# A change to a kernel

A Trainium2 kernel in raw Bass. Each change is traced through the code before it is run; then its result is given, and at the end why.

## The inputs

From the reference program:

~~~python
D_MODEL = 2048
BATCH = 1
SEQ = 256
DEPTH = 1
ATT_HEADS = 16
ATT_KV_HEADS = 2
HEAD_DIM = 64
ATT_WIDTH = ATT_HEADS * HEAD_DIM
KV_WIDTH = ATT_KV_HEADS * HEAD_DIM
GROUP = ATT_HEADS // ATT_KV_HEADS
WINDOW = 128
BLOCK = 128
ROT_DIM = HEAD_DIM // 4
ROPE_THETA = 500000.0
HG_HEADS = 8
HG_EXPAND = 128
HG_HEAD_V = 128
HG_F_WIDTH = HG_HEADS * HG_EXPAND
HG_V_WIDTH = HG_HEADS * HG_HEAD_V
CHUNK = 64
N_LB = DEPTH + 1
FFN_HIDDEN = ((8 * D_MODEL // 3 + 255) // 256) * 256
N_MOD = 6
IN_COLS = ATT_WIDTH + 2 * KV_WIDTH + 2 * HG_F_WIDTH + 2 * HG_V_WIDTH + 2 * D_MODEL
EPS = 1e-6
PLE_DIM = 256
ATT_HEAD_DIM = 64
ATT_WIDTH_2 = D_MODEL // 2
ATT_HEADS_2 = ATT_WIDTH_2 // ATT_HEAD_DIM
BAND_CHUNKS = 9
MAX_REL_DIST = 256
GLA_HEADS = 4
GLA_WIDTH = D_MODEL // 2
GLA_DV = GLA_WIDTH // GLA_HEADS
GLA_KEY_WIDTH = GLA_WIDTH // 2
GLA_DK = GLA_KEY_WIDTH // GLA_HEADS
GLA_GATE_RANK = 16
GLA_GATE_TAU = 16.0
MIX_WIDTH = ATT_WIDTH_2 + GLA_WIDTH
D_FF = 5632
CONV_WIDTH = 3
def setup_inputs(seed=0):
    out = dict(first_inputs(seed))
    for name, value in second_inputs(seed + 1).items():
        if name != "x":
            out[name + "_2"] = value
    return out
def setup_inputs(seed=0):
    import zlib
    import numpy as np
    out = dict(_drawn_inputs(seed))
    spreads = {}
    factors = {'attn_sinks': 2.68,
     'hg_lower_bounds': 3.502,
     'gla_norm_w_2': 3.563,
     'b_ffn_conv_2': 4.668,
     'norm_ple_w_2': 27.221,
     'att_rel_bias_2': 3.854}
    for name, (base, spread) in spreads.items():
        noise = np.random.default_rng([zlib.crc32(name.encode()), seed]).standard_normal(out[name].shape)
        drawn = base * np.exp(spread * noise) if base else spread * noise
        out[name] = __import__('jax').numpy.asarray(drawn.astype(out[name].dtype))
    for name, factor in factors.items():
        out[name] = (out[name] * factor).astype(out[name].dtype)
    return out
~~~

## The kernel

This version passes the check below. Parts that the changes do not touch are left out, as marked.

~~~python
from contextlib import ExitStack, contextmanager
import numpy as np
import concourse.bass as bass
from concourse import mybir
from concourse.alu_op_type import AluOpType as ALU
ACT = mybir.ActivationFunctionType
AX_X = mybir.AxisListType.X
F32 = mybir.dt.float32
F32R = mybir.dt.float32r
I32 = mybir.dt.int32
P = 128
TOK = 256
TT = TOK // P
D = 2048
KD = D // P
COLS = 512
KU = 4
EPS = 1e-6
ATT_H, KV_H, HD = 16, 2, 64
ATT_W, KV_W = ATT_H * HD, KV_H * HD
HG_H, HG_D = 8, 128
HG_W = HG_H * HG_D
CHUNK = 64
FFN = 5632
ROT_HALF = HD // 8
# ... lines 26 to 36 left out
RANK = 16
TAU = 16.0
PLE = 256
# ... lines 40 to 48 left out
INV_FREQ = np.float32(ROPE_THETA) ** (-np.arange(0, 2 * ROT_HALF, 2, dtype=np.float32)
# ... lines 50 to 53 left out
FFN_PARTS = [(0, 6), (6, 5)]
class Phase:
    def __init__(self, plan, iters, groups, mod=None):
        self.iters, self.groups = iters, groups
        self.halves, self.units, self.end, self.items = [], [], [], []
# ... lines 59 to 66 left out
        for g, (kt, cols) in enumerate(groups):
# ... lines 68 to 100 left out
        plan.fill = [a + iters * b for a, b in zip(plan.fill, per)]
        self.q0, self.qper = list(plan.q), [0, 0]
        self.pair, self.use = [], []
# ... lines 104 to 107 left out
        plan.q = [a + iters * b for a, b in zip(plan.q, self.qper)]
# ... lines 109 to 113 left out
        after = self.split_turn
        if idx + 1 < len(self.halves):
            after = self.split_at[self.halves[idx + 1][1]] + self.halves[idx + 1][2]
        full = 16 * (self.fill0[j % 4] + i * self.per[j % 4] + self.occ[j] + 1)
# ... lines 118 to 138 left out
    def done(self, i, g):
        g_, j, h, _ = self.halves[self.end[g] - 1]
        return 4 + self.split0 + i * self.split_turn + self.split_at[j] + h + 1
# ... lines 142 to 144 left out
    def freed(self, i, g):
        return self.free(i, g) + 1
class Plan:
    def __init__(self):
        self.n, self.split, self.fill, self.q, self.mod_units = 0, 0, [0] * 4, [0, 0], 0
        full = (KD, COLS)
# ... lines 151 to 159 left out
        self.mix_out2 = Phase(self, D // COLS // 2, [full, full])
        self.up2, self.down2 = [], []
# ... lines 162 to 169 stand in the diff
        for g in range(len(phase.groups)):
            if r == 0 and g == first - 1:
# ... lines 172 to 201 left out
def turns(eng, n):
    if n == 1:
        yield 0
    else:
        with eng.Fori(0, n) as i:
            yield i
def build_program(nc, a, out):
    plan = Plan()
    bank0 = bank_bases(plan)
    with ExitStack() as ctx:
        def sb(name, shape, dt=F32):
            return ctx.enter_context(nc.sbuf_tensor(name, shape, dt))
        sems = {}
        def sem(name):
            if name not in sems:
                sems[name] = ctx.enter_context(nc.semaphore(name))
            return sems[name]
        x = sb("x", [P, TT, D])
        tokbuf = sb("tokbuf", [P, TT, D])
        h_hi = sb("h_hi", [P, KD, TOK], F32R)
        h_lo = sb("h_lo", [P, KD, TOK], F32R)
# ... lines 223 to 227 left out
        tmp = sb("tmp", [P, 2, 2, TOK])
        ident = sb("ident", [P, P])
        ones = sb("ones", [P, P])
        cols = sb("cols", [P, P])
        mod_cols = sb("mod_cols", [P, 96])
        a_cols = sb("a_cols", [P, 2, KD])
# ... lines 234 to 236 left out
        level_mask = sb("level_mask", [P, len(LEVELS), P])
        causal = sb("causal", [P, P])
# ... lines 239 to 248 stand in the diff
        lb = sb("lb", [P, 6, HG_H])
        mx = sb("mx", [P, 2, 4, TT, 4])
        nmx = sb("nmx", [P, 2, 4, TT, 4])
        rsum = sb("rsum", [P, 2, 4, TT, 4])
        esink = sb("esink", [P, 4, TT, 4])
        den = sb("den", [P, 2, 4, TT, 4])
# ... lines 255 to 261 stand in the diff
        def place(name, kb, shape, dt=F32):
            size = 4
            for n in shape[1:]:
                size *= n
            assert kb * 1024 + size <= ARENA_KB * 1024, name
            return nc.alloc_sbuf_tensor_at(name, shape, dt, offset=ARENA0 + int(kb * 1024))
# ... lines 268 to 272 left out
        ada_acc = place("ada_acc", 32, [P, 2, COLS])
# ... lines 274 to 279 stand in the diff
        logf = place("logf", 16, [P, HG_H, TOK])
# ... lines 281 to 293 left out
        a_hi = place("a_hi", 0, [P, KD, TOK], F32R)
        a_lo = place("a_lo", 16, [P, KD, TOK], F32R)
# ... lines 296 to 300 left out
        hid_hi = place("hid_hi", 0, [P, 24, TOK], F32R)
        hid_lo = place("hid_lo", 24, [P, 24, TOK], F32R)
        act_g = place("act_g", 48, [P, 4, TOK])
        act_u = place("act_u", 52, [P, 4, TOK])
        hid = place("hid", 56, [P, 4, TOK])
# ... lines 306 to 312 left out
        kg = place("kg", 56, [P, GLA_H, TOK])
# ... lines 314 to 319 stand in the diff
        k_end = place("k_end", 12, [P, GLA_H, TOK])
# ... lines 321 to 325 left out
        p_hi = place("p_hi", 2, [P, PLE // P, TOK], F32R)
        p_lo = place("p_lo", 4, [P, PLE // P, TOK], F32R)
# ... lines 328 to 330 left out
        bank = ctx.enter_context(nc.psum_tensor("bank", [P, 4, COLS], F32))
        raw_full = [sem(f"raw_full{n}") for n in range(4)]
        split_hi, split_lo, w_used = sem("split_hi"), sem("split_lo"), sem("w_used")
        psum_free = [sem("psum_free0"), sem("psum_free1")]
        bank_full = [sem(f"bank_full{n}") for n in range(4)]
        bank_free = [sem(f"bank_free{n}") for n in range(4)]
# ... lines 337 to 350 left out
        def filled(name, b, k=0):
            return bank0[name][b] + k + 1
        def emptied(name, b, k=0):
            return fill(name, b, k) + 1
# ... lines 355 to 463 left out
        def load_phase(sp, ph, source):
            with turns(sp, ph.iters) as i:
                for j, (g, k0, nk, ncol) in enumerate(ph.units):
                    if g == "mod":
                        load_mod(sp, ph, i, j, k0)
                        continue
                    sp.wait_ge(split_lo, 2 * ph.unit_number(i, j) + 2)
                    if ph.iters > 1:
                        sp.sem_inc(sem("slot_seen"), 1)
                    sp.dma_start(raw[:, j % 4, 0:nk, 0:ncol], source(i, g, k0, nk, ncol)
                                 ).then_inc(raw_full[j % 4], 16)
        def split_w_hi(act, ph, i, first, last):
            for idx in range(first, last):
                m, slot, inc, _, rs, h, full, ncol = ph.half(i, idx)
                act.wait_ge(raw_full[rs], full)
                act.wait_ge(w_used, m + 1)
                nc.scalar.activation(w_hi[:, slot, :, 0:ncol], raw[:, rs, 2 * h:2 * h + 2, 0:ncol],
                                     ACT.Copy).then_inc(split_hi, inc)
        def split_w_lo(dve, ph, i, first, last):
            for idx in range(first, last):
                m, slot, _, _, rs, h, full, ncol = ph.half(i, idx)
                for kind, turn, n, number, inc in ph.vector_items(i, idx):
                    if kind == "mod":
                        add_mod(dve, ph, turn, n, number, inc)
                        continue
                    dve.wait_ge(split_hi, m + 1)
                    nc.vector.tensor_tensor(w_lo[:, slot, :, 0:ncol],
                                            raw[:, rs, 2 * h:2 * h + 2, 0:ncol],
                                            w_hi[:, slot, :, 0:ncol].bitcast(F32),
                                            ALU.subtract).then_inc(split_lo, inc)
        def span(ph, g, final=False):
            first = (ph.end[g - 1] if g else 0) + 4
            last = ph.end[g] + 4
# ... lines 497 to 509 stand in the diff
                    last = idx == stop - 1 and kk == 1
                    wh, wl = w_hi[:, slot, kk, :], w_lo[:, slot, kk, :]
                    if not transposed:
                        for t in range(TT):
                            o = ps[:, t, 0:ncol]
                            xh, xl = hi[:, k, t * P:(t + 1) * P], lo[:, k, t * P:(t + 1) * P]
                            pe.matmul(o, xh, wh[:, 0:ncol], start=first, stop=False,
                                      skip_group_check=True)
                            pe.matmul(o, xh, wl[:, 0:ncol], start=False, stop=False,
                                      skip_group_check=True)
                            mm = pe.matmul(o, xl, wh[:, 0:ncol], start=False, stop=last,
                                           skip_group_check=True)
                    else:
                        for f in range(-(-ncol // P)):
                            n = min(P, ncol - f * P)
                            o = ps[0:n, f // 2, (f % 2) * TOK:(f % 2 + 1) * TOK]
                            fh, fl = wh[:, f * P:f * P + n], wl[:, f * P:f * P + n]
                            pe.matmul(o, fh, hi[:, k, :], start=first and f % 2 == 0, stop=False,
                                      skip_group_check=True)
                            pe.matmul(o, fh, lo[:, k, :], start=False, stop=False,
                                      skip_group_check=True)
# ... lines 531 to 586 stand in the diff
                    act.wait_ge(sem("squares"), 2 * r + t)
                nc.scalar.activation(junk[:], src[:, t, :], ACT.Square,
                                     accum_out=stats[:, r, t:t + 1]).then_inc(sem("squares"), 1)
        def rms_pool(pool, chain, r):
            pool.wait_ge(sem("squares"), 2 * (r + 1))
            chain(nc.gpsimd.tensor_scalar(stats[:, r, 2:4], stats[:, r, 0:2], 1.0 / D, EPS,
                                          ALU.mult, ALU.add))
            nc.gpsimd.tensor_tensor(stats[:, r, 2:4], stats[:, r, 2:4], minus_half[:, 0:2],
                                    ALU.pow).then_inc(sem("rms"), 1)
# ... lines 596 to 602 stand in the diff
            for t in range(TT):
                chain(nc.vector.scalar_tensor_tensor(tokbuf[:, t, :], tokbuf[:, t, :],
                                                     stats[:, r, 2 + t:3 + t], gate_row[:],
                                                     ALU.mult, ALU.mult))
                ins = nc.vector.tensor_tensor(x[:, t, :], x[:, t, :], tokbuf[:, t, :], ALU.add)
# ... lines 608 to 809 left out
        W_pg, W_pp = weights("w_ple_gate_2"), weights("w_ple_proj_2")
        def cut(w, k0, nk, c0, ncol):
            return w[:, k0:k0 + nk, bass.ds(c0, ncol)]
# ... lines 813 to 816 left out
        ROW = {}
        at = 0
        for name, n in (("c", KD), ("g_pre_mix", KD), ("g_pre_ffn", KD), ("norm_mix_w_2", KD),
                        ("norm_ffn_w_2", KD), ("norm_ple_w_2", KD), ("hg_lower_bounds", 2 * HG_H),
                        ("b_gla_gate_2", GLA_H)):
            ROW[name] = at
# ... lines 823 to 828 stand in the diff
# ... lines 829 to 839 left out
        def _(sp):
# ... lines 841 to 881 left out
            for part, (g0, n) in enumerate(FFN_PARTS):
                load_phase(sp, plan.up2[part], lambda i, g, k0, nk, ncol: cut(
# ... lines 884 to 892 stand in the diff
                sp.dma_start(o[:, t, :], tokbuf[:, t, :]).then_inc(sem("stored"), 16)
# ... lines 894 to 901 stand in the diff
# ... lines 902 to 904 left out
# ... lines 905 to 911 stand in the diff
                split_w_hi(act, ph, 0, *span(ph, g))
                act.wait_ge(w_used, ph.done(0, g))
# ... lines 914 to 962 left out
# ... lines 963 to 969 stand in the diff
                    split_w_hi(act, ph, i, *span(ph, g))
                    if g % 2 == 0:
                        act.wait_ge(w_used, ph.done(i, g))
# ... lines 973 to 979 stand in the diff
                    split_w_hi(act, ph, i, *span(ph, g))
                    act.wait_ge(w_used, ph.done(i, g))
                    nc.scalar.activation(tokbuf[:, :, bass.ds(i * 2 * COLS + g * COLS, COLS)],
                                         psum[g][:], ACT.Copy).then_inc(psum_free[g], 1)
            act.wait_ge(psum_free[1], plan.mix_out.freed(1, 1))
            act.wait_ge(psum_free[0], plan.mix_out.freed(1, 0))
            act.wait_ge(sem("mod_summed"), 12)
# ... lines 987 to 993 stand in the diff
                with turns(act, ph.iters) as i:
                    split_w_hi(act, ph, i, *span(ph, 0))
                    act.wait_ge(w_used, ph.done(i, 0))
# ... lines 997 to 1002 left out
                                         ).then_inc(sem("hid_hi"), 1)
# ... lines 1004 to 1015 left out
            act.dma_start(toep[:], bass.AP(tensor=bias_tab.tensor, offset=DIST - (P - 1),
# ... lines 1017 to 1023 stand in the diff
            for g in range(len(ph.groups)):
                split_w_hi(act, ph, 0, *span(ph, g))
                act.wait_ge(w_used, ph.done(0, g))
# ... lines 1027 to 1062 left out
            nc.scalar.activation(ebuf[1][:], lg[:], ACT.Exp, scale=-1.0).then_inc(sem("gla_exp"), 1)
# ... lines 1064 to 1077 stand in the diff
                    for g in range(2):
                        split_w_hi(act, ph, i, *span(ph, g))
                        act.wait_ge(w_used, ph.done(i, g))
                        if g == 0:
                            act.wait_ge(sem("hid_ready"), 1 + g0 + i)
# ... lines 1083 to 1091 left out
                                                 ).then_inc(sem("gelu"), 1)
                    act.wait_ge(sem("hid_ready"), 2 + g0 + i)
                    nc.scalar.activation(hid_hi[:, bass.ds(i * 4, 4), :], hid[:], ACT.Copy
                                         ).then_inc(sem("hid2_hi"), 1)
# ... lines 1096 to 1099 left out
            act.wait_ge(psum_free[1], plan.down2[1].freed(1, 1))
            act.dma_start(p_tok[:], a["p_2"].rearrange("l b (t p) c -> p (l b t) c", p=P)
                          ).then_inc(sem("p_full"), 16)
# ... lines 1103 to 1118 stand in the diff
            chain = Chain(dve, "dve_order")
            dve.sem_inc(split_lo, 8)
            dve.sem_inc(psum_free[0], 1)
            dve.sem_inc(psum_free[1], 1)
            for b in range(4):
# ... lines 1124 to 1131 stand in the diff
                dve.wait_ge(bank_full[b], filled("conv", b))
                nc.vector.tensor_copy(conv_cols[:, b, :], bank[:, b, 0:nconv]).then_inc(bank_free[b], 1)
            dve.wait_ge(bank_free[0], emptied("cols", 0))
# ... lines 1135 to 1279 left out
            for part, (g0, n) in enumerate(FFN_PARTS):
                ph = plan.up1[part]
                with turns(dve, ph.iters) as i:
                    split_w_lo(dve, ph, i, *span(ph, 0))
# ... lines 1284 to 1297 stand in the diff
                        dve.wait_ge(psum_free[g], plan.down1[0].freed(1, g))
# ... lines 1299 to 1307 left out
                        mod_dve(dve, ph, i, g)
# ... lines 1309 to 1315 stand in the diff
                if 8 <= g < 12:
# ... lines 1317 to 1361 left out
            with turns(dve, ph.iters) as i:
                for g in range(2):
                    split_w_lo(dve, ph, i, *span(ph, g))
                    dve.wait_ge(w_used, ph.done(i, g))
# ... lines 1366 to 1372 stand in the diff
                    for g in range(2):
# ... lines 1374 to 1376 left out
                        for tap, back in ((1, 1), (0, 2)):
                            for f in range(4):
                                c = bass.ds((i + g0) * 4 + g * (FFN // P) + f, 1)
                                u = psum[g][:, f // 2, (f % 2) * TOK:(f % 2 + 1) * TOK - back]
                                ins = nc.vector.scalar_tensor_tensor(
                                    dst[:, f, back:], u, conv_cols[:, tap, c], dst[:, f, back:],
                                    ALU.mult, ALU.add)
                            if tap == 1:
# ... lines 1385 to 1399 stand in the diff
                        split_w_lo(dve, ph, i, *span(ph, g))
                        dve.wait_ge(w_used, ph.done(i, g))
                        xs = x[:, :, bass.ds(i * 2 * COLS + g * COLS, COLS)]
# ... lines 1403 to 1419 stand in the diff
            for t in range(TT):
                nc.vector.scalar_tensor_tensor(tokbuf[:, t, :], x[:, t, :], stats[:, 7, 2 + t:3 + t],
                                               out_row[:], ALU.mult, ALU.mult).then_inc(sem("result"), 1)
        @block.gpsimd
# ... lines 1424 to 1429 stand in the diff
            chain(nc.gpsimd.memset(ident[:], 0.0))
# ... lines 1431 to 1434 left out
            for f in range(ROT_HALF):
                ins = nc.gpsimd.memset(invf[:, f:f + 1], float(INV_FREQ[f]))
# ... lines 1437 to 1501 left out
            with turns(pool, ph.iters) as i:
# ... lines 1503 to 1510 stand in the diff
                                    ).then_inc(sem("mirror_ready"), 1)
            pool.wait_ge(bank_free[0], emptied("attn1_v3", 0))
            nc.gpsimd.memset(scores2[:], 0.0).then_inc(sem("scores2_zero"), 1)
# ... lines 1514 to 1521 stand in the diff
            pe.sem_inc(sem("ada_summed"), 2)
# ... lines 1523 to 1535 left out
            for n, g0 in ADA:
                with turns(pe, n // 2) as i:
                    for gg in range(2):
# ... lines 1539 to 1541 left out
                        pe.wait_ge(sem("ada_read"), g + 1)
# ... lines 1543 to 1553 stand in the diff
                        pe.wait_ge(bank_free[b % 4], fill("rope", b % 4, b // 4))
                        for n in range(2):
                            for t in range(TT):
                                pair = 2 * b + n
                                mm = pe.transpose(
# ... lines 1559 to 1591 left out
            for g in (7, 8):
                pe.wait_ge(psum_free[plan.mix_in.pair[g]], plan.mix_in.freed(0, g))
# ... lines 1594 to 1636 stand in the diff
# ... lines 1637 to 1660 left out
            for g in (11, 12):
                pe.wait_ge(psum_free[ph.pair[g]], ph.freed(0, g))
# ... lines 1663 to 1696 stand in the diff
# ... lines 1697 to 1715 left out
~~~

## The check

Each version is built for the chip and then run in the instruction-level simulator with its race detector on. The run must end, and the outputs must be finite and agree with the reference within bounds. A version can fail by a data race, a semaphore race, a deadlock, NaN or inf, wrong values, a read of memory that it has not written, or a refusal by the build. The simulator fills memory that was never written with NaN and refuses most reads of bytes that still belong to an earlier tile.

## Change 1, to the kernel above

~~~diff
--- before.py
+++ after.py
@@ -162,8 +162,7 @@
         for _, n in FFN_PARTS:
             self.up2.append(Phase(self, n, [full, full]))
             self.down2.append(Phase(self, 2, [(4 * n, COLS), (4 * n, COLS)]))
-        self.ple = Phase(self, D // COLS - 1, [full, (PLE // P, COLS)])
-        self.ple_last = Phase(self, 1, [full, (PLE // P, COLS)])
+        self.ple = Phase(self, 1, [full, (PLE // P, COLS)] * (D // COLS))
 def bank_uses(plan):
     uses = [("cols", (1, 0, 0, 0)), ("conv", (1, 1, 1, 1)), ("norm0", (2, 2, 2, 2))]
     def hooks(r, phase, first):
@@ -239,10 +238,8 @@
         scan_keep = sb("scan_keep", [P, COLS])
         stats = sb("stats", [P, 8, 4])
         minus_half = sb("minus_half", [P, 16])
+        diag = sb("diag", [P, TT, P])
         trig = sb("trig", [P, 2, TT, ROT_HALF])
-        pos_i = sb("pos_i", [P, TT], I32)
-        pos_f = sb("pos_f", [P, TT])
-        invf = sb("invf", [P, ROT_HALF])
         sinks = sb("sinks", [P, ATT_H])
         hg_gain = sb("hg_gain", [P, HG_D])
         gla_gain = sb("gla_gain", [P, GLA_DV])
@@ -255,7 +252,6 @@
         rden = sb("rden", [P, 2, 4, TT, 4])
         hstat = sb("hstat", [P, 2, 2, 16])
         ends = sb("ends", [P, 2, 8, TOK // CHUNK])
-        lr_tok = sb("lr_tok", [P, TT, RANK])
         ARENA_KB = 66
         ARENA0 = nc.sbuf_usable_end // 32 * 32 - ARENA_KB * 1024
         assert nc.sbuf_base <= ARENA0, (nc.sbuf_base, ARENA0, nc.sbuf_usable_end)
@@ -274,6 +270,9 @@
         ada_b = place("ada_b", 36, [1, 2, COLS])
         conv_rows = place("conv_rows", 48, [2 * FFN // P, 4, P])
         rows = place("rows", 51, [P, P])
+        pos_i = place("pos_i", 53, [P, TT], I32)
+        pos_f = place("pos_f", 53.25, [P, TT])
+        invf = place("invf", 53.5, [P, ROT_HALF])
         rope = place("rope", 52, [P, 6, 2, TT * ROT_HALF])
         qs = place("qs", 0, [P, HG_H, TOK])
         key = place("key", 8, [P, HG_H, TOK])
@@ -314,6 +313,7 @@
         w_up_g = place("w_up_g", 60, [RANK, GLA_H * GLA_DK])
         gate_lr = place("gate_lr", 62, [RANK, TOK])
         mirror = place("mirror", 63, [P, P])
+        lr_tok = place("lr_tok", 63.5, [P, TT, RANK])
         vg = place("vg", 24, [P, TT, A2])
         lg = place("lg", 0, [P, GLA_H, TOK])
         ebuf = [place("ebuf0", 4, [P, GLA_H, TOK]), place("ebuf1", 8, [P, GLA_H, TOK])]
@@ -497,13 +497,15 @@
             if final:
                 first, last = min(first, len(ph.halves)), min(last, len(ph.halves))
             return first, last
-        def products(pe, ph, i, g, hi, lo, k_first=0, transposed=False):
+        def products(pe, ph, i, g, hi, lo, k_first=0, transposed=False, ready=None):
             ps = psum[ph.pair[g]]
             pe.wait_ge(psum_free[ph.pair[g]], ph.free(i, g))
             start, stop = (ph.end[g - 1] if g else 0), ph.end[g]
             for idx in range(start, stop):
                 _, slot, inc, m, _, _, _, ncol = ph.half(i, idx)
                 pe.wait_ge(split_lo, 8 + m + 1)
+                if ready:
+                    tile_ready(pe, ready, (k_first + ph.halves[idx][3]) // 2)
                 for kk in range(2):
                     k = k_first + ph.halves[idx][3] + kk
                     first = idx == start and kk == 0
@@ -531,56 +533,69 @@
                             mm = pe.matmul(o, fl, hi[:, k, :], start=False, stop=last,
                                            skip_group_check=True)
                 mm.then_inc(w_used, inc)
-        def transpose_pe(pe, stage, src, tiles):
+        def transpose_pe(pe, stage, src, tiles, r=None):
             for b in range(tiles // 2):
                 pe.wait_ge(bank_free[b % 4], fill(stage, b % 4, b // 4))
                 for k in range(2):
                     for t in range(TT):
-                        mm = pe.transpose(bank[:, b % 4, (2 * k + t) * P:(2 * k + t + 1) * P],
-                                          src[:, t, (2 * b + k) * P:(2 * b + k + 1) * P], ident[:])
+                        o = bank[:, b % 4, (2 * k + t) * P:(2 * k + t + 1) * P]
+                        tile = src[:, t, (2 * b + k) * P:(2 * b + k + 1) * P]
+                        if r is None:
+                            mm = pe.transpose(o, tile, ident[:])
+                        else:
+                            mm = pe.matmul(o, tile, diag[:, t, :], start=(k == 0 and t == 0),
+                                           stop=(k == 1 and t == 1), skip_group_check=True)
                 mm.then_inc(bank_full[b % 4], 1)
-        def split_act(act, stage, hi, tiles, scaled):
+        def split_act(act, stage, hi, tiles, gain=None, shift=None):
             for b in range(tiles // 2):
-                if scaled:
-                    act.wait_ge(bank_free[b % 4], emptied(stage, b % 4, b // 4))
-                    src = tmp[:, b % 2, :, :]
-                else:
-                    act.wait_ge(bank_full[b % 4], filled(stage, b % 4, b // 4))
-                    src = bank[:, b % 4, :].rearrange("p (k t) -> p k t", k=2)
-                nc.scalar.activation(hi[:, 2 * b:2 * b + 2, :], src, ACT.Copy
-                                     ).then_inc(sem(f"{stage}_hi"), 1)
+                act.wait_ge(bank_full[b % 4], filled(stage, b % 4, b // 4))
+                if gain is None:
+                    nc.scalar.activation(hi[:, 2 * b:2 * b + 2, :],
+                                         bank[:, b % 4, :].rearrange("p (k t) -> p k t", k=2),
+                                         ACT.Copy).then_inc(sem(f"{stage}_hi"), 1)
+                    continue
+                for k in range(2):
+                    f = 2 * b + k
+                    more = {"bias": shift[:, f:f + 1]} if shift is not None else {}
+                    nc.scalar.activation(hi[:, f, :], bank[:, b % 4, k * TOK:(k + 1) * TOK],
+                                         ACT.Identity, scale=gain[:, f:f + 1], **more
+                                         ).then_inc(sem(f"{stage}_hi"), 1)
         def split_dve(dve, stage, hi, lo, tiles, gain=None, shift=None):
-            def lower(b):
-                dve.wait_ge(sem(f"{stage}_hi"), b + 1)
-                src = (tmp[:, b % 2, :, :] if gain is not None
-                       else bank[:, b % 4, :].rearrange("p (k t) -> p k t", k=2))
-                ins = nc.vector.tensor_tensor(lo[:, 2 * b:2 * b + 2, :], src,
-                                              hi[:, 2 * b:2 * b + 2, :].bitcast(F32), ALU.subtract)
-                ins.then_inc(bank_free[b % 4] if gain is None else sem(f"{stage}_lo"), 1)
             for b in range(tiles // 2):
-                if gain is not None:
+                if gain is None:
+                    dve.wait_ge(sem(f"{stage}_hi"), b + 1)
+                    nc.vector.tensor_tensor(lo[:, 2 * b:2 * b + 2, :],
+                                            bank[:, b % 4, :].rearrange("p (k t) -> p k t", k=2),
+                                            hi[:, 2 * b:2 * b + 2, :].bitcast(F32), ALU.subtract
+                                            ).then_inc(bank_free[b % 4], 1)
+                    continue
+                if shift is not None:
                     dve.wait_ge(bank_full[b % 4], filled(stage, b % 4, b // 4))
                     if b >= 2:
-                        dve.wait_ge(sem(f"{stage}_lo"), b - 1)
+                        dve.wait_ge(bank_free[(b - 2) % 4], emptied(stage, (b - 2) % 4, (b - 2) // 4))
                     for k in range(2):
                         f = 2 * b + k
-                        ins = nc.vector.tensor_scalar(
+                        nc.vector.tensor_scalar(
                             tmp[:, b % 2, k, :], bank[:, b % 4, k * TOK:(k + 1) * TOK],
-                            gain[:, f:f + 1], shift[:, f:f + 1] if shift is not None else None,
-                            ALU.mult, *([ALU.add] if shift is not None else []))
-                    ins.then_inc(bank_free[b % 4], 1)
-                    if b:
-                        lower(b - 1)
-                else:
-                    lower(b)
-            if gain is not None:
-                lower(tiles // 2 - 1)
-        def split_done(pe, stage, tiles, scaled):
-            if scaled:
-                pe.wait_ge(sem(f"{stage}_lo"), tiles // 2)
-            else:
-                for b in range(min(4, tiles // 2)):
-                    pe.wait_ge(bank_free[b], emptied(stage, b, (tiles // 2 - 1 - b) // 4))
+                            gain[:, f:f + 1], shift[:, f:f + 1], ALU.mult, ALU.add
+                            ).then_inc(sem("scaled"), 1)
+                    scaled[0] += 2
+                    dve.wait_ge(sem(f"{stage}_hi"), 2 * b + 2)
+                    dve.wait_ge(sem("scaled"), scaled[0])
+                    nc.vector.tensor_tensor(lo[:, 2 * b:2 * b + 2, :], tmp[:, b % 2, :, :],
+                                            hi[:, 2 * b:2 * b + 2, :].bitcast(F32), ALU.subtract
+                                            ).then_inc(bank_free[b % 4], 1)
+                    continue
+                dve.wait_ge(sem(f"{stage}_hi"), 2 * b + 2)
+                for k in range(2):
+                    f = 2 * b + k
+                    ins = nc.vector.scalar_tensor_tensor(
+                        lo[:, f, :], bank[:, b % 4, k * TOK:(k + 1) * TOK], gain[:, f:f + 1],
+                        hi[:, f, :].bitcast(F32), ALU.mult, ALU.subtract)
+                ins.then_inc(bank_free[b % 4], 1)
+        scaled = [0]
+        def tile_ready(pe, stage, b):
+            pe.wait_ge(bank_free[b % 4], emptied(stage, b % 4, b // 4))
         def squares_act(act, r, src):
             for t in range(TT):
                 if r or t:
@@ -596,7 +611,7 @@
         def normed_dve(dve, r):
             dve.wait_ge(sem("rms"), r + 1)
             for t in range(TT):
-                nc.vector.tensor_scalar(tokbuf[:, t, :], x[:, t, :], stats[:, r, 2 + t:3 + t], None,
+                nc.vector.tensor_scalar(diag[:, t, :], ident[:], stats[:, r, 2 + t:3 + t], None,
                                         ALU.mult).then_inc(sem("normed"), 1)
         def residual_dve(dve, chain, r):
             dve.wait_ge(sem("rms"), r + 1)
@@ -823,6 +838,8 @@
             param(rows[at:at + n, :], tiles_of(a[name]))
             at += n
         N_ROWS = at
+        def gain_of(name):
+            return cols[:, ROW[name]:ROW[name] + KD]
         param(x[:, :, :], a["x"].rearrange("b (t p) d -> p (b t) d", p=P))
         N_FIRST = len(PARAMS)
         nconv = 2 * FFN // P
@@ -884,9 +901,8 @@
                     W_fu2, k0, nk, (i + g0) * COLS + g * FFN, ncol))
                 load_phase(sp, plan.down2[part], lambda i, g, k0, nk, ncol: cut(
                     W_fd2, 4 * g0 + k0, nk, i * 2 * COLS + g * COLS, ncol))
-            for ph, first in ((plan.ple, 0), (plan.ple_last, D // COLS - 1)):
-                load_phase(sp, ph, lambda i, g, k0, nk, ncol: cut(
-                    (W_pg, W_pp)[g], k0, nk, (i + first) * COLS, ncol))
+            load_phase(sp, plan.ple, lambda i, g, k0, nk, ncol: cut(
+                (W_pg, W_pp)[g % 2], k0, nk, g // 2 * COLS, ncol))
             o = out.rearrange("b (t p) d -> p (b t) d", p=P)
             for t in range(TT):
                 sp.wait_ge(sem("result"), t + 1)
@@ -894,8 +910,6 @@
             sp.wait_ge(sem("stored"), 16 * TT)
         @block.scalar
         def _(act):
-            act.sem_inc(sem("hid_hi"), 1)
-            act.sem_inc(sem("hid2_hi"), 1)
             for i in range(N_FIRST, N_ALL):
                 act.dma_start(*PARAMS[i]).then_inc(sem("params"), 16)
             act.wait_ge(sem("angles"), 1)
@@ -905,7 +919,7 @@
             nc.scalar.activation(lb[:, 3:5, :], lb[:, 1:3, :], ACT.Exp).then_inc(sem("lb_exp"), 1)
             act.wait_ge(sem("params_first"), 16 * N_FIRST)
             squares_act(act, 0, x)
-            split_act(act, "norm0", h_hi, KD, True)
+            split_act(act, "norm0", h_hi, KD, a_cols[:, 0, :], mod_cols[:, 0:KD])
             ph = plan.mix_in
             split_w_hi(act, ph, 0, 0, 4)
             for g in range(len(ph.groups)):
@@ -963,7 +977,7 @@
             act.wait_ge(sem("mod_summed"), len(plan.mix_in.sums))
             act.dma_start(gate_row[:], a["g_post_mix"][0, :].partition_broadcast(P)
                           ).then_inc(sem("mix_gain_full"), 16)
-            split_act(act, "heads0", a_hi, KD, False)
+            split_act(act, "heads0", a_hi, KD)
             ph = plan.mix_gate
             with turns(act, ph.iters) as i:
                 for g in range(4):
@@ -973,7 +987,7 @@
                         act.wait_ge(psum_free[1], ph.freed(i, g + 1) - 2)
                         nc.scalar.activation((sig_a, None, sig_b)[g][:], psum[0][:], ACT.Sigmoid
                                              ).then_inc(psum_free[0], 1)
-            split_act(act, "merged", h_hi, KD, False)
+            split_act(act, "merged", h_hi, KD)
             ph = plan.mix_out
             with turns(act, ph.iters) as i:
                 for g in range(2):
@@ -987,7 +1001,7 @@
             squares_act(act, 1, tokbuf)
             act.wait_ge(sem("x_ready"), 2)
             squares_act(act, 2, x)
-            split_act(act, "norm1", h_hi, KD, True)
+            split_act(act, "norm1", h_hi, KD, a_cols[:, 1, :], mod_cols[:, 3 * KD:4 * KD])
             for part, (g0, n) in enumerate(FFN_PARTS):
                 ph = plan.up1[part]
                 n0 = g0
@@ -1017,7 +1031,7 @@
                                            ap=[[1, P], [2 * DIST + 1, ATT_H], [1, TOK]])
                           ).then_inc(sem("toep_full"), 16)
             squares_act(act, 4, x)
-            split_act(act, "norm2", h_hi, KD, True)
+            split_act(act, "norm2", h_hi, KD, gain_of("norm_mix_w_2"))
             act.wait_ge(sem("rms"), 5)
             act.dma_start(w_up_g[:], a["w_gla_gate_up_2"][0]).then_inc(sem("w_up_g_full"), 16)
             ph = plan.mix_in2
@@ -1064,14 +1078,14 @@
             act.wait_ge(sem("gla_diff"), 1)
             nc.scalar.activation(k_end[:], k_end[:], ACT.Exp).then_inc(sem("gla_exp"), 1)
             recurrence_act(act, 1)
-            split_act(act, "heads1", h_hi, KD, False)
+            split_act(act, "heads1", h_hi, KD)
             ph = plan.mix_out2
             with turns(act, ph.iters) as i:
                 for g in range(2):
                     split_w_hi(act, ph, i, *span(ph, g))
             act.wait_ge(psum_free[1], ph.freed(1, 1))
             squares_act(act, 5, x)
-            split_act(act, "norm3", h_hi, KD, True)
+            split_act(act, "norm3", h_hi, KD, gain_of("norm_ffn_w_2"))
             for part, (g0, n) in enumerate(FFN_PARTS):
                 ph = plan.up2[part]
                 with turns(act, ph.iters) as i:
@@ -1103,16 +1117,17 @@
             act.dma_start(out_row[:], a["final_norm_w_2"].partition_broadcast(P)
                           ).then_inc(sem("out_row_full"), 16)
             squares_act(act, 6, x)
-            split_act(act, "ple", p_hi, 2, False)
-            split_act(act, "norm4", h_hi, KD, True)
-            for ph, final in ((plan.ple, False), (plan.ple_last, True)):
-                with turns(act, ph.iters) as i:
-                    split_w_hi(act, ph, i, *span(ph, 0, final))
-                    act.wait_ge(w_used, ph.done(i, 0))
-                    act.wait_ge(sem("ple_added"), i + (4 if final else 1))
+            split_act(act, "ple", p_hi, 2)
+            split_act(act, "norm4", h_hi, KD, gain_of("norm_ple_w_2"))
+            ph = plan.ple
+            for g in range(len(ph.groups)):
+                split_w_hi(act, ph, 0, *span(ph, g, True))
+                if g % 2 == 0:
+                    act.wait_ge(w_used, ph.done(0, g))
+                    if g:
+                        act.wait_ge(sem("ple_added"), g // 2)
                     nc.scalar.activation(sig_p[:], psum[0][:], ACT.Sigmoid).then_inc(psum_free[0], 1)
-                    split_w_hi(act, ph, i, *span(ph, 1, final))
-            act.wait_ge(sem("ple_added"), 5)
+            act.wait_ge(sem("ple_added"), 4)
             squares_act(act, 7, x)
         @block.vector
         def _(dve):
@@ -1124,8 +1139,6 @@
                 dve.sem_inc(bank_free[b], 1)
             dve.sem_inc(sem("ada_used"), 4)
             dve.sem_inc(sem("ada_read"), 2)
-            dve.sem_inc(sem("hid_ready"), 1)
-            dve.sem_inc(sem("ple_added"), 1)
             dve.wait_ge(bank_full[0], filled("cols", 0))
             nc.vector.tensor_copy(cols[:, 0:N_ROWS], bank[:, 0, 0:N_ROWS]).then_inc(bank_free[0], 1)
             for b in range(4):
@@ -1284,14 +1297,10 @@
                     split_w_lo(dve, ph, i, *span(ph, 1))
                     dve.wait_ge(psum_free[0], ph.freed(i, 0))
                     dve.wait_ge(w_used, ph.done(i, 1))
-                    dve.wait_ge(sem("hid_hi"), g0 + i + 1)
+                    dve.wait_ge(sem("hid_lo"), g0 + i + 1)
                     nc.vector.tensor_tensor(hid[:], act_g[:],
                                             psum[1][:].rearrange("p b (f t) -> p (b f) t", t=TOK),
                                             ALU.mult).then_inc(psum_free[1], 1)
-                    dve.wait_ge(sem("hid_hi"), g0 + i + 2)
-                    nc.vector.tensor_tensor(hid_lo[:, bass.ds(4 * i, 4), :], hid[:],
-                                            hid_hi[:, bass.ds(4 * i, 4), :].bitcast(F32), ALU.subtract
-                                            ).then_inc(sem("hid_lo"), 1)
                 ph = plan.down1[part]
                 if part == 1:
                     for g in range(2):
@@ -1309,7 +1318,7 @@
             dve.wait_ge(bank_free[3], emptied("mod_down1", 3, 1))
             residual_dve(dve, chain, 3)
             normed_dve(dve, 4)
-            split_dve(dve, "norm2", h_hi, h_lo, KD, cols[:, ROW["norm_mix_w_2"]:ROW["norm_mix_w_2"] + KD])
+            split_dve(dve, "norm2", h_hi, h_lo, KD, gain_of("norm_mix_w_2"))
             ph = plan.mix_in2
             for g in range(len(ph.groups)):
                 split_w_lo(dve, ph, 0, *span(ph, g))
@@ -1366,7 +1375,7 @@
                     xs = x[:, :, bass.ds(i * 2 * COLS + g * COLS, COLS)]
                     nc.vector.tensor_tensor(xs, xs, psum[g][:], ALU.add).then_inc(psum_free[g], 1)
             normed_dve(dve, 5)
-            split_dve(dve, "norm3", h_hi, h_lo, KD, cols[:, ROW["norm_ffn_w_2"]:ROW["norm_ffn_w_2"] + KD])
+            split_dve(dve, "norm3", h_hi, h_lo, KD, gain_of("norm_ffn_w_2"))
             for part, (g0, n) in enumerate(FFN_PARTS):
                 ph = plan.up2[part]
                 with turns(dve, ph.iters) as i:
@@ -1385,15 +1394,6 @@
                                 ins.then_inc(sem("conv_tap1"), 1)
                                 dve.wait_ge(sem("conv_tap1"), 2 * (g0 + i) + g + 1)
                         ins.then_inc(psum_free[g], 1)
-                    dve.wait_ge(psum_free[1], ph.freed(i, 1))
-                    dve.wait_ge(sem("gelu"), g0 + i + 1)
-                    dve.wait_ge(sem("hid2_hi"), g0 + i + 1)
-                    nc.vector.tensor_tensor(hid[:], act_g[:], act_u[:], ALU.mult
-                                            ).then_inc(sem("hid_ready"), 1)
-                    dve.wait_ge(sem("hid2_hi"), g0 + i + 2)
-                    nc.vector.tensor_tensor(hid_lo[:, bass.ds(4 * i, 4), :], hid[:],
-                                            hid_hi[:, bass.ds(4 * i, 4), :].bitcast(F32), ALU.subtract
-                                            ).then_inc(sem("hid2_lo"), 1)
                 ph = plan.down2[part]
                 with turns(dve, ph.iters) as i:
                     for g in range(2):
@@ -1403,17 +1403,17 @@
                         nc.vector.tensor_tensor(xs, xs, psum[g][:], ALU.add).then_inc(psum_free[g], 1)
             split_dve(dve, "ple", p_hi, p_lo, 2)
             normed_dve(dve, 6)
-            split_dve(dve, "norm4", h_hi, h_lo, KD, cols[:, ROW["norm_ple_w_2"]:ROW["norm_ple_w_2"] + KD])
-            for ph, final, i0 in ((plan.ple, False, 0), (plan.ple_last, True, D // COLS - 1)):
-                with turns(dve, ph.iters) as i:
-                    split_w_lo(dve, ph, i, *span(ph, 0, final))
-                    split_w_lo(dve, ph, i, *span(ph, 1, final))
-                    dve.wait_ge(psum_free[0], ph.freed(i, 0))
-                    dve.wait_ge(w_used, ph.done(i, 1))
+            split_dve(dve, "norm4", h_hi, h_lo, KD, gain_of("norm_ple_w_2"))
+            ph = plan.ple
+            for g in range(len(ph.groups)):
+                split_w_lo(dve, ph, 0, *span(ph, g, True))
+                if g % 2:
+                    dve.wait_ge(psum_free[0], ph.freed(0, g - 1))
+                    dve.wait_ge(w_used, ph.done(0, g))
                     nc.vector.tensor_tensor(sig_p[:], sig_p[:], psum[1][:], ALU.mult
                                             ).then_inc(psum_free[1], 1)
-                    dve.wait_ge(psum_free[1], ph.freed(i, 1))
-                    xs = x[:, :, bass.ds((i + i0) * COLS, COLS)]
+                    dve.wait_ge(psum_free[1], ph.freed(0, g))
+                    xs = x[:, :, g // 2 * COLS:(g // 2 + 1) * COLS]
                     nc.vector.tensor_tensor(xs, xs, sig_p[:], ALU.add).then_inc(sem("ple_added"), 1)
             dve.wait_ge(sem("out_row_full"), 16)
             dve.wait_ge(sem("rms"), 8)
@@ -1424,6 +1424,14 @@
         def _(pool):
             chain = Chain(pool, "pool_order")
             pool.sem_inc(sem("merged_sum"), 1)
+            pool.sem_inc(sem("hid_lo"), 1)
+            pool.sem_inc(sem("hid2_lo"), 1)
+            pool.sem_inc(sem("hid_ready"), 1)
+            def hidden_lo(pool, i, g0, name):
+                pool.wait_ge(sem(f"{name}_hi"), g0 + i + 1)
+                nc.gpsimd.tensor_tensor(hid_lo[:, bass.ds(4 * i, 4), :], hid[:],
+                                        hid_hi[:, bass.ds(4 * i, 4), :].bitcast(F32), ALU.subtract
+                                        ).then_inc(sem(f"{name}_lo"), 1)
             def keep_where(view, base, channel, pattern, fill_value, op=ALU.is_ge):
                 chain(nc.gpsimd.affine_select(out=view, in_=view, compare_op=op, fill=fill_value,
                                               base=base, pattern=pattern, channel_multiplier=channel))
@@ -1503,8 +1511,13 @@
                 pool.wait_ge(psum_free[1], ph.freed(i, 3))
                 nc.gpsimd.tensor_tensor(tokbuf[:, :, bass.ds(i * COLS, COLS)], part_a[:], part_b[:],
                                         ALU.add).then_inc(sem("merged_sum"), 1)
-            for r in range(1, 5):
-                rms_pool(pool, chain, r)
+            rms_pool(pool, chain, 1)
+            rms_pool(pool, chain, 2)
+            for part, (g0, n) in enumerate(FFN_PARTS):
+                with turns(pool, n) as i:
+                    hidden_lo(pool, i, g0, "hid")
+            rms_pool(pool, chain, 3)
+            rms_pool(pool, chain, 4)
             chain(nc.gpsimd.memset(mirror[:], 0.0))
             nc.gpsimd.affine_select(out=mirror[:], in_=mirror[:], compare_op=ALU.not_equal, fill=1.0,
                                     base=-(P - 1), pattern=[[1, P]], channel_multiplier=1
@@ -1514,8 +1527,18 @@
             for g in (9, 10):
                 pool.wait_ge(psum_free[plan.mix_in2.pair[g]], plan.mix_in2.freed(0, g))
             recurrence_pool(pool, chain, 1, gla_gain)
-            for r in range(5, 8):
-                rms_pool(pool, chain, r)
+            rms_pool(pool, chain, 5)
+            for part, (g0, n) in enumerate(FFN_PARTS):
+                ph = plan.up2[part]
+                with turns(pool, n) as i:
+                    pool.wait_ge(psum_free[1], ph.freed(i, 1))
+                    pool.wait_ge(sem("gelu"), g0 + i + 1)
+                    pool.wait_ge(sem("hid2_lo"), g0 + i + 1)
+                    nc.gpsimd.tensor_tensor(hid[:], act_g[:], act_u[:], ALU.mult
+                                            ).then_inc(sem("hid_ready"), 1)
+                    hidden_lo(pool, i, g0, "hid2")
+            rms_pool(pool, chain, 6)
+            rms_pool(pool, chain, 7)
         @block.tensor
         def _(pe):
             pe.sem_inc(w_used, 4)
@@ -1543,11 +1566,11 @@
                         sum_pe(pe, ada_acc[:, gg, :], ada_b[:, gg, :], bank[:, gg, :], False
                                ).then_inc(sem("ada_summed"), 1)
             pe.wait_ge(sem("normed"), 2)
-            transpose_pe(pe, "norm0", tokbuf, KD)
-            split_done(pe, "norm0", KD, True)
+            transpose_pe(pe, "norm0", x, KD, 0)
             ph = plan.mix_in
             for g in range(len(ph.groups)):
-                products(pe, ph, 0, g, h_hi, h_lo, transposed=3 <= g < 7)
+                products(pe, ph, 0, g, h_hi, h_lo, transposed=3 <= g < 7,
+                         ready="norm0" if g == 0 else None)
                 if g == 3:
                     pe.wait_ge(sem("roped"), 4)
                     for b in range(5):
@@ -1594,43 +1617,41 @@
             recurrence_pe(pe, 0, 3)
             pe.wait_ge(sem("heads0_ready"), 1)
             transpose_pe(pe, "heads0", tokbuf, KD)
-            split_done(pe, "heads0", KD, False)
             ph = plan.mix_gate
             with turns(pe, ph.iters) as i:
                 products(pe, ph, i, 0, h_hi, h_lo)
-                products(pe, ph, i, 1, a_hi, a_lo)
+                products(pe, ph, i, 1, a_hi, a_lo, ready="heads0")
                 products(pe, ph, i, 2, h_hi, h_lo)
-                products(pe, ph, i, 3, a_hi, a_lo, k_first=ATT_W // P)
+                products(pe, ph, i, 3, a_hi, a_lo, k_first=ATT_W // P, ready="heads0")
             pe.wait_ge(sem("merged_sum"), ph.iters + 1)
             transpose_pe(pe, "merged", tokbuf, KD)
-            split_done(pe, "merged", KD, False)
             ph = plan.mix_out
             with turns(pe, ph.iters) as i:
                 for g in range(2):
-                    products(pe, ph, i, g, h_hi, h_lo)
+                    products(pe, ph, i, g, h_hi, h_lo, ready="merged" if g == 0 else None)
                     mod_pe(pe, ph, i, g)
             pe.wait_ge(sem("normed"), 4)
-            transpose_pe(pe, "norm1", tokbuf, KD)
-            split_done(pe, "norm1", KD, True)
+            transpose_pe(pe, "norm1", x, KD, 2)
             for part, (g0, n) in enumerate(FFN_PARTS):
                 ph = plan.up1[part]
                 with turns(pe, ph.iters) as i:
                     for g in range(2):
-                        products(pe, ph, i, g, h_hi, h_lo, transposed=True)
-                pe.wait_ge(sem("hid_lo"), g0 + n)
+                        products(pe, ph, i, g, h_hi, h_lo, transposed=True,
+                                 ready="norm1" if g == 0 and part == 0 else None)
+                pe.wait_ge(sem("hid_lo"), g0 + n + 1)
                 ph = plan.down1[part]
                 with turns(pe, ph.iters) as i:
                     for g in range(2):
                         products(pe, ph, i, g, hid_hi, hid_lo)
                         mod_pe(pe, ph, i, g)
             pe.wait_ge(sem("normed"), 6)
-            transpose_pe(pe, "norm2", tokbuf, KD)
-            split_done(pe, "norm2", KD, True)
+            transpose_pe(pe, "norm2", x, KD, 4)
             ph = plan.mix_in2
             pe.wait_ge(sem("toep_full"), 16)
             pe.wait_ge(sem("mirror_ready"), 1)
             for g in range(len(ph.groups)):
-                products(pe, ph, 0, g, h_hi, h_lo, transposed=g < 4 or g in (6, 7))
+                products(pe, ph, 0, g, h_hi, h_lo, transposed=g < 4 or g in (6, 7),
+                         ready="norm2" if g == 0 else None)
                 if 8 <= g < 12:
                     values_pe(pe, 1, g - 8, pt2, va)
                 if 7 <= g < 11:
@@ -1663,34 +1684,31 @@
             recurrence_pe(pe, 1, 1)
             pe.wait_ge(sem("heads1_ready"), 1)
             transpose_pe(pe, "heads1", tokbuf, KD)
-            split_done(pe, "heads1", KD, False)
             ph = plan.mix_out2
             with turns(pe, ph.iters) as i:
                 for g in range(2):
-                    products(pe, ph, i, g, h_hi, h_lo)
+                    products(pe, ph, i, g, h_hi, h_lo, ready="heads1" if g == 0 else None)
             pe.wait_ge(sem("normed"), 8)
-            transpose_pe(pe, "norm3", tokbuf, KD)
-            split_done(pe, "norm3", KD, True)
+            transpose_pe(pe, "norm3", x, KD, 5)
             for part, (g0, n) in enumerate(FFN_PARTS):
                 ph = plan.up2[part]
                 with turns(pe, ph.iters) as i:
                     for g in range(2):
-                        products(pe, ph, i, g, h_hi, h_lo, transposed=True)
-                pe.wait_ge(sem("hid2_lo"), g0 + n)
+                        products(pe, ph, i, g, h_hi, h_lo, transposed=True,
+                                 ready="norm3" if g == 0 and part == 0 else None)
+                pe.wait_ge(sem("hid2_lo"), g0 + n + 1)
                 ph = plan.down2[part]
                 with turns(pe, ph.iters) as i:
                     for g in range(2):
                         products(pe, ph, i, g, hid_hi, hid_lo)
             pe.wait_ge(sem("p_full"), 16)
             transpose_pe(pe, "ple", p_tok, 2)
-            split_done(pe, "ple", 2, False)
+            tile_ready(pe, "ple", 0)
             pe.wait_ge(sem("normed"), 10)
-            transpose_pe(pe, "norm4", tokbuf, KD)
-            split_done(pe, "norm4", KD, True)
-            for ph in (plan.ple, plan.ple_last):
-                with turns(pe, ph.iters) as i:
-                    products(pe, ph, i, 0, h_hi, h_lo)
-                    products(pe, ph, i, 1, p_hi, p_lo)
+            transpose_pe(pe, "norm4", x, KD, 6)
+            for g in range(0, len(plan.ple.groups), 2):
+                products(pe, plan.ple, 0, g, h_hi, h_lo, ready="norm4" if g == 0 else None)
+                products(pe, plan.ple, 0, g + 1, p_hi, p_lo)
 _INS = ["x", "c", "positions", "w_ada", "b_ada", "g_pre_mix", "g_post_mix", "g_pre_ffn",
         "g_post_ffn", "w_in", "attn_sinks", "w_attn_proj", "hg_lower_bounds", "hg_norm",
         "w_hgrn_proj", "w_out", "w_ffn_in", "w_ffn_out", "p_2", "norm_mix_w_2", "w_in_2",
~~~

### Trace

1. Diff inventory, in order.
- `Plan`: `ple` and `ple_last` become one `Phase(self, 1, ...)` of 8 groups.
- SBUF: `diag` [P,2,P] added; `pos_i`, `pos_f`, `invf`, `lr_tok` move into the arena at 53, 53.25, 53.5 and 63.5 KB.
- `products`: optional `ready` wait on `bank_free`.
- `transpose_pe`: with `r`, a matmul of `x` against `diag`.
- `split_act`/`split_dve`: ACT reads `bank` with `gain`/`shift`; DVE forms `lo`; new semaphore `scaled`; `split_done` becomes `tile_ready`.
- `normed_dve`: writes `diag`. `gain_of` slices `cols`.
- Loads, ACT, DVE and PE of `ple`: unrolled, `psum[0]`, `psum[1]`, `sig_p`, `ple_added`.
- `hid_hi`, `hid2_hi` lose their seeds; `hid_lo`, `hid2_lo`, `hid_ready` are seeded by Pool; Pool forms `hid_lo` and, for layer 2, `hid`.
- PE waits: `g0 + n + 1`.

2. Normalising matmul. The stationary tile is x[token, d] and the moving operand is diag[token, token'], so the output is x[token', d] times that token's scale, as needed. `start` is true only for k=0, t=0. The Trainium skill (PSUM page) says this clears the bits of the whole bank, so the three later column ranges find clear bits and overwrite. All four ranges are disjoint. Each of the 8 uses of a norm stage gives one `bank_full`, as before.

3. Lifetime of `diag` and `x`. PE waits `normed` 2, 4, 6, 8, 10, and each `normed_dve` increments twice. `diag` for r=2 is written after `rms` 3, which follows the whole first mixer, so PE has finished with r=0. Does DVE write `x` while PE transposes it? After norm3 the next writes are in down2, behind `w_used`; after norm4 the first add is behind `ph.done(0, 1)`, which PE posts after its transposes. `ident` comes from Pool; DVE first waits `bank_full[0]` for "cols", whose PE transpose already needs `ident`. Closed.

4. Split without shift. For b=0, ACT gives `norm2_hi` 1 and 2; DVE waits 2b+2=2; b=7 waits 16 of 16. DVE computes bank*gain-hi and the second of its instructions increments `bank_free`. ACT has finished reading the bank by then. `cols` is written behind the first `bank_free[0]`, long before.

5. Split with shift. DVE waits `bank_full`, writes `tmp[:, b % 2, k]`, two `scaled` increments, then waits `scaled[0]`: 2 at b=0, 10 at b=4, 16 at b=7; norm1 continues to 32. Reuse of `tmp` at b=2 waits the emptying of bank 0, and at b=7 that of bank 1, second turn. The values are closed: hi and tmp are both x*gain+shift, up to rounding.

6. Same split, other side: ACT also waits only `bank_full`, so ACT and DVE may read one bank together. Both are reads, so neither can change the other's bytes. The Trainium skill (PSUM page) does say that two engines reading one bank and quadrant collide on silicon. Whether the race detector treats read with read as a conflict is not settled by any printed line. This stays a real risk.

7. ACT's new reads of `a_cols` and `mod_cols`. ACT is ordered behind `normed` through PE. If DVE writes these before `normed_dve`, the read is ordered. Those DVE lines are left out, so their place relative to `normed_dve` cannot be checked. Open, not a shown fault.

8. `ready`. For norm0 the half with k=0 waits bank 0, b=0; k=14 gives b=7, bank 3, turn 1. Group 0 spans all 16 tiles, so later groups need no wait. For mix_gate, group 1 takes tiles from 0 and group 3 from 8 (b from 4), each with its own waits. `bank_free` implies `lo`, which followed `hi`. Inside the loops the waited value is constant and stays met. `tile_ready(pe, "ple", 0)` covers the only pair of the 2 tiles.

9. Layer 1 hidden. Pool seeds `hid_lo` to 1. Turn 0: DVE waits 1, writes `hid`; ACT copies, `hid_hi` 1; Pool waits 1, subtracts, `hid_lo` 2. Turn 3: DVE waits 4, which is the seed plus three finished turns, so both readers of `hid` are done. Part 0 ends at 7 and PE waits 0+6+1=7; part 1 ends at 12 and PE waits 6+5+1=12. Does Pool overwrite `hid_lo` of part 0 while down1 reads it? Pool follows `hid_hi`, which follows the new `hid`, which DVE writes after `ph.done(i, 1)` of up1[1]; PE has passed down1[0]. Closed. All operands are SBUF, so Pool may take them.

10. Layer 2 hidden. Pool waits `freed(i, 1)`, `gelu` g0+i+1 and `hid2_lo` g0+i+1, all met at i=0 once ACT and DVE finish the turn. It increments `hid_ready` to 2; ACT waits 2+g0+i=2, writes `hid_hi`, `hid2_hi` 1; Pool subtracts, `hid2_lo` 2. Next turn ACT waits `hid_ready` 1+g0+i=2 before group 0, so it overwrites `act_g` and `act_u` only after Pool's multiply. DVE's taps update `dst` in place, so they need the base value first; the lines that make it are left out, but ACT's printed wait precedes that turn's work. Totals 7 and 12 match PE. Pool's `rms_pool` calls 1, 2, loops, 3, 4 follow ACT's squares order; 5, loops, 6, 7 likewise.

11. `ple`. A full group has 8 halves and the small one 1, so ends are 8, 9, 17, 18, 26, 27, 35, 36. With `final`, spans are 4-12, 12-13, 13-21, 21-22, 22-30, 30-31, 31-36, 36-36. Halves 0 to 3 come from the preceding phase's last span. ACT's half 12 needs half 8 used, PE's group 1; that needs `psum[1]`, free at first. DVE then multiplies, adds, `ple_added` 1. ACT group 2 needs halves 9 to 16 used; DVE reaches 13 after its group 1, so no cycle. The second sigmoid waits `ple_added` 1, the third 2, the fourth 3, and the end 4. Loads use g // 2 * COLS: 0, 512, 1024, 1536. The pair assignment is left out; the old phases used groups 0 and 1 on pairs 0 and 1.

12. Space. `rope` takes 6*2*16*4=768 bytes, 52 to 52.75 KB, clear of 53; `pos_f` and `invf` stay within 32 bytes of their starts. `mirror` ends at 63.5, where `lr_tok` takes 128 bytes. Unprinted arena entries cannot be excluded. `diag` adds 1024 bytes per partition and the tensors moved out hold 176 by their sizes alone; the total cannot be formed, and growth is small.

13. Weighing. No certain fault follows from the printed counts. The remaining risks are the unordered ACT and DVE reads of one bank in step 6, then the unprinted writers of `a_cols` and `mod_cols` in step 7, then the arena. The riskiest new access across engines is Pool's `hid_lo` write, closed by `pool.wait_ge(sem(f"{name}_hi"), g0 + i + 1)`. The forecast is that the version passes, with a race as the main alternative.

Verdict before the run: it passes the check (chance of passing: 66 in 100).

### Result

The version failed with a data race.

~~~text
PsumBankConflict: PSUM bank conflict (core 0): Activation READ(bank) and the earlier DVE READ(bank) both use PSUM bank 4, partitions 0-31, and nothing orders them: the earlier instruction is DVE instruction #167 and engine Activation is only synchronized with DVE instructions through #165.
Prior Instruction I-5448 : DVE TensorScalarPtr out=[dt.float32@tmp_set+256:[[1024, 128], [1, 256]]] in=[dt.float32@bank_set+256:[[2048, 128], [1, 256]], dt.float32@a_cols_set+1:[[32, 128], [1, 1]], dt.float32@mod_cols_set+1:[[96, 128], [1, 1]]] op0=AluOpType.mult reverse0=False op1=AluOpType.add reverse1=False apply_transpose=False is_tensor_scalar_addr=False is_scalar_tensor_tensor=False is_tensor_tensor_scan=False negate_second_output=False  update:S[scaled]++1
Current Instruction I-2257 : ACT Activation wait:S[bank_full0]>=3 out=[dt.float32r@h_hi_set:[[4096, 128], [1, 256]]] in=[dt.float32@bank_set:[[2048, 128], [1, 256]], dt.float32@mod_cols_set:[[96, 128], [1, 1]], dt.float32@a_cols_set:[[32, 128], [1, 1]], 0] func=ActivationFunctionType.Identity  update:S[norm0_hi]++1
~~~

## Trying a fix

Step 6 named this fault. DVE #167 is the k=1 `tensor_scalar` of norm0's b=0; Activation's first `norm0_hi` read of that bank waits only `bank_full0` and knows DVE through #165. The repair can put one engine's reads behind the other's, as the split without shift does.

~~~diff
--- before.py
+++ after.py
@@ -571,5 +571,5 @@
                     continue
                 if shift is not None:
-                    dve.wait_ge(bank_full[b % 4], filled(stage, b % 4, b // 4))
+                    dve.wait_ge(sem(f"{stage}_hi"), 2 * b + 2)
                     if b >= 2:
                         dve.wait_ge(bank_free[(b - 2) % 4], emptied(stage, (b - 2) % 4, (b - 2) // 4))
@@ -581,5 +581,4 @@
                             ).then_inc(sem("scaled"), 1)
                     scaled[0] += 2
-                    dve.wait_ge(sem(f"{stage}_hi"), 2 * b + 2)
                     dve.wait_ge(sem("scaled"), scaled[0])
                     nc.vector.tensor_tensor(lo[:, 2 * b:2 * b + 2, :], tmp[:, b % 2, :, :],
~~~

DVE now reads the bank after both of ACT's reads, and ACT itself waited `bank_full`. The next PE fill waits `bank_free`, which follows DVE's subtraction, so a later ACT read is ordered too. ACT waits for nothing from the same b of DVE, so no cycle arises, and every count stays. What weighs against a pass is a second fault behind this early stop: the unprinted writers of `a_cols` and `mod_cols`, or arena neighbours. Chance of passing: 70 in 100.

The patched version passed the check.

The run bears out the cause: with DVE's reads of the bank behind ACT's two, the check passes. The order added is what the fault lacked, so the patch cures it; the patched version was not run on a chip. ACT still forms `hi` straight from `bank`. Given up is only the overlap of the two engines on one bank in the `shift` path. `norm0` and `norm1` share that path, and the other two paths of `split_dve` already wait for `{stage}_hi` before they read the bank.

## Why change 1 failed

The Trainium skill's PSUM page decides the case: two engines on one bank and quadrant must be ordered, reads against reads and disjoint columns included. A shared `bank_full` orders both behind PE, not one behind the other.

Before the change, DVE alone read the bank in the scaled path; ACT read `tmp` behind `emptied(stage, b % 4, b // 4)`.

On silicon the fault would show if the reads overlap: the page measured ScalarE-read with VectorE-read raising `PSUM_COLLISION`, mostly with wrong data.

The trace in hindsight. Step 6 reached the exact pair and then judged it by the wrong test: "Both are reads, so neither can change the other's bytes." That is true of the bank's contents, but a bank conflict is not an ordinary data race. The PSUM page, cited in the same step, includes reads against reads and says that colliding readers mostly get wrong data. The step left the case as a "real risk", and step 13 then forecast a pass over it.

The printed code was enough to see that the order was missing. Step 5 counted `scaled` correctly (2, 10, 16, then 32), but in the failing version DVE alone waits on that semaphore, so it orders nothing for ACT. Step 13's "No certain fault follows from the printed counts" is false: the missing order holds on every schedule, although an actual overlap depends on timing.

The patched version keeps the counts of steps 4, 8, 9 and 11, and it passed.

To carry over. When a change makes two of TensorE, ScalarE and VectorE access one PSUM bank in the same 32-partition quadrant, look for waits, direct or through another engine, that order one engine's access behind the other's. A shared wait on the producer is not enough, even when both only read and their columns are disjoint.
